# Ordering of the prefetched modulation-weight column loads against the outgoing mLSTM state in a four-layer hybrid diffusion step

A Trainium2 kernel in raw Bass, reviewed for correctness before it was run.

## The reference

~~~python
import jax
import jax.numpy as jnp
from jax import lax
import numpy as np
D_MODEL = 1024
BATCH = 1
SEQ = 128
DEPTH = 4
DEC_BATCH = 1
DEC_SEQ = 128
PAST_LEN = 128
GRID_W = 64
N_MIXERS = 3
N_A = (DEPTH + 2) // 3
N_B = (DEPTH + 1) // 3
N_C = DEPTH // 3
NORM_EPS = 1e-6
D_FF = 256 * ((8 * D_MODEL // 3 + 255) // 256)
FFN_CONV = 3
ML_D_IN = 2 * D_MODEL
ML_HEADS = 4
ML_DK = ML_D_IN // (2 * ML_HEADS)
ML_DV = ML_D_IN // ML_HEADS
ML_CONV = 3
ML_CHUNK = 128
HEAD_DIM = 64
SWA_HEADS = D_MODEL // HEAD_DIM
SWA_KV = SWA_HEADS // 4
SWA_WINDOW = 128
Q_BLOCK = 128
ROPE_BASE = 10000.0
NA_HEADS = D_MODEL // HEAD_DIM
NA_KH = 8
NA_KW = 16
NEG_INF = -1e30
kernel_name = 'hybrid_mlstm_swa_natten_diffusion_step'
def _rmsnorm(x, w):
    xf = x.astype(jnp.float32)
    y = xf * lax.rsqrt(jnp.mean(xf * xf, axis=-1, keepdims=True) + NORM_EPS)
    return (y * w.astype(jnp.float32)).astype(x.dtype)
def _dwconv(x, w, b):
    K, C = w.shape
    y = lax.conv_general_dilated(x, w[:, None, :].astype(x.dtype), window_strides=(1,),
                                 padding=[(K // 2, K // 2)],
                                 dimension_numbers=('NWC', 'WIO', 'NWC'),
                                 feature_group_count=C)
    return y + b.astype(x.dtype)
def _heads(x, n):
    B, T, _ = x.shape
    return x.reshape(B, T, n, -1).transpose(0, 2, 1, 3)
def _unheads(x):
    B, n, T, hd = x.shape
    return x.transpose(0, 2, 1, 3).reshape(B, T, n * hd)
def _split_qkv(h, w, n_q, n_kv):
    qkv = h @ w
    a, b = n_q * HEAD_DIM, (n_q + n_kv) * HEAD_DIM
    return _heads(qkv[..., :a], n_q), _heads(qkv[..., a:b], n_kv), _heads(qkv[..., b:], n_kv)
def _axial_rope(x):
    T, hd = x.shape[2], x.shape[3]
    half = hd // 2
    quarter = half // 2
    pos = jnp.arange(T)
    row = (pos // GRID_W).astype(jnp.float32)
    col = (pos % GRID_W).astype(jnp.float32)
    inv = jnp.power(ROPE_BASE, -jnp.arange(quarter, dtype=jnp.float32) / quarter)
    def rot(xs, p):
        ang = p[:, None] * inv[None, :]
        cos, sin = jnp.cos(ang), jnp.sin(ang)
        x1 = xs[..., :quarter].astype(jnp.float32)
        x2 = xs[..., quarter:].astype(jnp.float32)
        return jnp.concatenate([x1 * cos - x2 * sin, x2 * cos + x1 * sin], axis=-1)
    return jnp.concatenate([rot(x[..., :half], row), rot(x[..., half:], col)], axis=-1).astype(x.dtype)
def _q_blocks(q, n_kv, bs):
    B, H, T, hd = q.shape
    return jnp.moveaxis(q.reshape(B, n_kv, H // n_kv, T // bs, bs, hd), 3, 0)
def _merge_blocks(o):
    nb, B, KV, G, bs, hd = o.shape
    return jnp.moveaxis(o, 0, 3).reshape(B, KV * G, nb * bs, hd)
def _attend(q, parts, sink):
    scale = q.shape[-1] ** -0.5
    logits = []
    for k_, v_, bias in parts:
        s = jnp.einsum('bkgqd,bksd->bkgqs', q, k_).astype(jnp.float32) * scale
        if bias is not None:
            s = s + bias
        logits.append(s)
    if sink is not None:
        logits.append(jnp.broadcast_to(sink.astype(jnp.float32)[None, :, :, None, None],
                                       logits[0].shape[:-1] + (1,)))
    p = jax.nn.softmax(jnp.concatenate(logits, axis=-1), axis=-1)
    out, off = None, 0
    for k_, v_, _ in parts:
        n = k_.shape[2]
        o = jnp.einsum('bkgqs,bksd->bkgqd', p[..., off:off + n].astype(v_.dtype), v_)
        out = o if out is None else out + o
        off += n
    return out
def _ctx_attention(q, k, v, sink):
    qb = _q_blocks(q, k.shape[1], Q_BLOCK)
    o = lax.map(lambda qq: _attend(qq, ((k, v, None),), sink), qb)
    return _merge_blocks(o)
def _swa_latent(q, k, v, k_ctx, v_ctx, sink):
    T = q.shape[2]
    span = Q_BLOCK + 2 * SWA_WINDOW
    pad = ((0, 0), (0, 0), (SWA_WINDOW, SWA_WINDOW), (0, 0))
    kp, vp = jnp.pad(k, pad), jnp.pad(v, pad)
    qb = _q_blocks(q, k.shape[1], Q_BLOCK)
    def block(args):
        qq, j = args
        s = j * Q_BLOCK
        k_loc = lax.dynamic_slice_in_dim(kp, s, span, axis=2)
        v_loc = lax.dynamic_slice_in_dim(vp, s, span, axis=2)
        qpos = s + jnp.arange(Q_BLOCK)
        kpos = s - SWA_WINDOW + jnp.arange(span)
        valid = (jnp.abs(qpos[:, None] - kpos[None, :]) <= SWA_WINDOW) & (kpos[None, :] >= 0) & (kpos[None, :] < T)
        bias = jnp.where(valid, 0.0, NEG_INF).astype(jnp.float32)
        return _attend(qq, ((k_loc, v_loc, bias), (k_ctx, v_ctx, None)), sink)
    o = lax.map(block, (qb, jnp.arange(T // Q_BLOCK)))
    return _merge_blocks(o)
def _na_latent(q, k, v, k_ctx, v_ctx, rpb):
    H, T = q.shape[1], q.shape[2]
    rows = T // GRID_W
    kh = min(NA_KH, rows)
    cq = jnp.arange(GRID_W)
    cs = jnp.clip(cq - NA_KW // 2, 0, GRID_W - NA_KW)
    col_valid = (cq[None, :] >= cs[:, None]) & (cq[None, :] < cs[:, None] + NA_KW)
    dc = jnp.clip(cq[None, :] - cq[:, None], -(NA_KW - 1), NA_KW - 1) + (NA_KW - 1)
    mask = jnp.broadcast_to(col_valid[:, None, :], (GRID_W, kh, GRID_W)).reshape(GRID_W, kh * GRID_W)
    qb = _q_blocks(q, H, GRID_W)
    def block(args):
        qq, r = args
        rs = jnp.clip(r - kh // 2, 0, rows - kh)
        k_loc = lax.dynamic_slice_in_dim(k, rs * GRID_W, kh * GRID_W, axis=2)
        v_loc = lax.dynamic_slice_in_dim(v, rs * GRID_W, kh * GRID_W, axis=2)
        dr = rs + jnp.arange(kh) - r + (NA_KH - 1)
        tab = jnp.take(rpb, dr, axis=1)
        bias = tab[:, :, dc]
        bias = bias.transpose(0, 2, 1, 3).reshape(H, GRID_W, kh * GRID_W).astype(jnp.float32)
        bias = jnp.where(mask[None], bias, NEG_INF)[None, :, None]
        return _attend(qq, ((k_loc, v_loc, bias), (k_ctx, v_ctx, None)), None)
    o = lax.map(block, (qb, jnp.arange(rows)))
    return _merge_blocks(o)
def _mlstm_scan(q, k, v, ig, fg, C0, n0, m0):
    B, NH, T, DK = q.shape
    L = ML_CHUNK
    nc = T // L
    f32 = jnp.float32
    def chunks(a):
        return jnp.moveaxis(a.reshape(a.shape[:2] + (nc, L) + a.shape[3:]), 2, 0)
    qs = chunks(q.astype(f32) * DK ** -0.5)
    ks = chunks(k.astype(f32))
    vs = chunks(v.astype(f32))
    iss = chunks(ig.astype(f32))
    lfs = chunks(jax.nn.log_sigmoid(fg.astype(f32)))
    causal = jnp.tril(jnp.ones((L, L), dtype=bool))
    def step(carry, xs):
        C, n, m = carry
        qc, kc, vc, ic, lfc = xs
        b = jnp.cumsum(lfc, axis=-1)
        a = b + m[..., None]
        D = jnp.where(causal, b[..., :, None] - b[..., None, :] + ic[..., None, :], NEG_INF)
        m_t = jnp.maximum(a, jnp.max(D, axis=-1))
        w_inter = jnp.exp(a - m_t)
        S = jnp.einsum('bhtk,bhsk->bhts', qc, kc) * jnp.exp(D - m_t[..., None])
        num = w_inter[..., None] * jnp.einsum('bhtk,bhkv->bhtv', qc, C) + jnp.einsum('bhts,bhsv->bhtv', S, vc)
        den = w_inter * jnp.einsum('bhtk,bhk->bht', qc, n) + jnp.sum(S, axis=-1)
        h = num / jnp.maximum(jnp.abs(den), jnp.exp(-m_t))[..., None]
        bL = b[..., -1]
        m_new = m_t[..., -1]
        w_C = jnp.exp(bL + m - m_new)
        w_s = jnp.exp(bL[..., None] - b + ic - m_new[..., None])
        C_new = w_C[..., None, None] * C + jnp.einsum('bhs,bhsk,bhsv->bhkv', w_s, kc, vc)
        n_new = w_C[..., None] * n + jnp.einsum('bhs,bhsk->bhk', w_s, kc)
        return (C_new, n_new, m_new), h
    (C, n, m), h = lax.scan(step, (C0.astype(f32), n0.astype(f32), m0.astype(f32)),
                            (qs, ks, vs, iss, lfs))
    h = jnp.moveaxis(h, 0, 2).reshape(B, NH, T, -1)
    return h, C, n, m
def _mlstm_mixer(h, C0, n0, m0, w_up, conv_w, conv_b, w_qk, w_v, w_gate, b_gate, norm_w, skip, w_down):
    B, T, _ = h.shape
    xz = h @ w_up
    x_m, z = xz[..., :ML_D_IN], xz[..., ML_D_IN:]
    x_c = jax.nn.silu(_dwconv(x_m, conv_w, conv_b))
    qk = x_c @ w_qk
    q = _heads(qk[..., :ML_HEADS * ML_DK], ML_HEADS)
    k = _heads(qk[..., ML_HEADS * ML_DK:], ML_HEADS)
    v = _heads(x_m @ w_v, ML_HEADS)
    g = (x_m @ w_gate + b_gate).astype(jnp.float32).reshape(B, T, 2, 2, ML_HEADS).transpose(2, 3, 0, 4, 1)
    h_f, C_f, n_f, m_f = _mlstm_scan(q, k, v, g[0, 0], g[0, 1], C0[:, 0], n0[:, 0], m0[:, 0])
    h_b, C_b, n_b, m_b = _mlstm_scan(jnp.flip(q, 2), jnp.flip(k, 2), jnp.flip(v, 2),
                                     jnp.flip(g[1, 0], 2), jnp.flip(g[1, 1], 2),
                                     C0[:, 1], n0[:, 1], m0[:, 1])
    hs = h_f + jnp.flip(h_b, 2)
    mu = jnp.mean(hs, axis=-1, keepdims=True)
    var = jnp.mean(jnp.square(hs - mu), axis=-1, keepdims=True)
    hn = _unheads((hs - mu) * lax.rsqrt(var + NORM_EPS)).astype(h.dtype) * norm_w
    out = (hn + skip * x_c) * jax.nn.silu(z)
    return (out @ w_down, jnp.stack([C_f, C_b], axis=1), jnp.stack([n_f, n_b], axis=1),
            jnp.stack([m_f, m_b], axis=1))
def _conv_ffn(h, w_up, conv_w, conv_b, w_down):
    u = _dwconv(h @ w_up, conv_w, conv_b)
    g, val = u[..., :D_FF], u[..., D_FF:]
    return (jax.nn.silu(g) * val) @ w_down
def setup_inputs(seed: int = 0) -> dict:
    key = jax.random.key(seed)
    ks = iter(jax.random.split(key, 48))
    def nrm(shape, scale=1.0):
        return jax.random.normal(next(ks), shape, jnp.float32) * scale
    b_i = nrm((N_A, 2, 1, ML_HEADS), 0.1)
    b_f = 3.0 + nrm((N_A, 2, 1, ML_HEADS), 0.5)
    ml_b_gate = jnp.concatenate([b_i, b_f], axis=2).reshape(N_A, 4 * ML_HEADS)
    return {
        'x_prompt': nrm((BATCH, SEQ, D_MODEL)),
        'x_sample': nrm((DEC_BATCH, DEC_SEQ, D_MODEL)),
        'state_mlstm_C': nrm((DEC_BATCH, N_A, 2, ML_HEADS, ML_DK, ML_DV), 0.1),
        'state_mlstm_n': nrm((DEC_BATCH, N_A, 2, ML_HEADS, ML_DK), 0.5),
        'state_mlstm_m': nrm((DEC_BATCH, N_A, 2, ML_HEADS), 1.0),
        'cache_swa_k': nrm((DEC_BATCH, N_B, SWA_KV, PAST_LEN, HEAD_DIM)),
        'cache_swa_v': nrm((DEC_BATCH, N_B, SWA_KV, PAST_LEN, HEAD_DIM)),
        'cache_na_k': nrm((DEC_BATCH, N_C, NA_HEADS, PAST_LEN, HEAD_DIM)),
        'cache_na_v': nrm((DEC_BATCH, N_C, NA_HEADS, PAST_LEN, HEAD_DIM)),
        'c': nrm((DEC_BATCH, D_MODEL)),
        'c_ctx': nrm((D_MODEL,)),
        'ada_w': nrm((DEPTH, D_MODEL, 6 * D_MODEL), 0.5 * D_MODEL ** -0.5),
        'ada_b': nrm((DEPTH, 6 * D_MODEL), 0.02),
        'norm_w': 1.0 + nrm((DEPTH, 2, D_MODEL), 0.02),
        'final_norm_w': 1.0 + nrm((D_MODEL,), 0.02),
        'ffn_w_up': nrm((DEPTH, D_MODEL, 2 * D_FF), D_MODEL ** -0.5),
        'ffn_conv_w': nrm((DEPTH, FFN_CONV, 2 * D_FF), FFN_CONV ** -0.5),
        'ffn_conv_b': nrm((DEPTH, 2 * D_FF), 0.02),
        'ffn_w_down': nrm((DEPTH, D_FF, D_MODEL), D_FF ** -0.5),
        'ml_w_up': nrm((N_A, D_MODEL, 2 * ML_D_IN), D_MODEL ** -0.5),
        'ml_conv_w': nrm((N_A, ML_CONV, ML_D_IN), ML_CONV ** -0.5),
        'ml_conv_b': nrm((N_A, ML_D_IN), 0.02),
        'ml_w_qk': nrm((N_A, ML_D_IN, 2 * ML_HEADS * ML_DK), ML_D_IN ** -0.5),
        'ml_w_v': nrm((N_A, ML_D_IN, ML_HEADS * ML_DV), ML_D_IN ** -0.5),
        'ml_w_gate': nrm((N_A, ML_D_IN, 4 * ML_HEADS), 0.1 * ML_D_IN ** -0.5),
        'ml_b_gate': ml_b_gate,
        'ml_norm_w': 1.0 + nrm((N_A, ML_D_IN), 0.02),
        'ml_skip': 1.0 + nrm((N_A, ML_D_IN), 0.02),
        'ml_w_down': nrm((N_A, ML_D_IN, D_MODEL), ML_D_IN ** -0.5),
        'swa_w_qkv': nrm((N_B, D_MODEL, (SWA_HEADS + 2 * SWA_KV) * HEAD_DIM), D_MODEL ** -0.5),
        'swa_sink': nrm((N_B, SWA_HEADS), 0.5),
        'swa_w_o': nrm((N_B, SWA_HEADS * HEAD_DIM, D_MODEL), (SWA_HEADS * HEAD_DIM) ** -0.5),
        'na_w_qkv': nrm((N_C, D_MODEL, 3 * NA_HEADS * HEAD_DIM), D_MODEL ** -0.5),
        'na_rpb': nrm((N_C, NA_HEADS, 2 * NA_KH - 1, 2 * NA_KW - 1), 0.1),
        'na_w_o': nrm((N_C, NA_HEADS * HEAD_DIM, D_MODEL), (NA_HEADS * HEAD_DIM) ** -0.5),
    }
def reference(x_prompt, x_sample, state_mlstm_C, state_mlstm_n, state_mlstm_m,
              cache_swa_k, cache_swa_v, cache_na_k, cache_na_v, c, c_ctx,
              ada_w, ada_b, norm_w, final_norm_w,
              ffn_w_up, ffn_conv_w, ffn_conv_b, ffn_w_down,
              ml_w_up, ml_conv_w, ml_conv_b, ml_w_qk, ml_w_v, ml_w_gate, ml_b_gate,
              ml_norm_w, ml_skip, ml_w_down,
              swa_w_qkv, swa_sink, swa_w_o,
              na_w_qkv, na_rpb, na_w_o):
    xc, xl = x_prompt, x_sample
    Bp, Bd = xc.shape[0], xl.shape[0]
    sc = jax.nn.silu(c_ctx)
    sl = jax.nn.silu(c)
    C0 = jnp.zeros((Bp, 2, ML_HEADS, ML_DK, ML_DV), jnp.float32)
    n0 = jnp.zeros((Bp, 2, ML_HEADS, ML_DK), jnp.float32)
    m0 = jnp.zeros((Bp, 2, ML_HEADS), jnp.float32)
    new_C, new_n, new_m = [], [], []
    new_sk, new_sv, new_nk, new_nv = [], [], [], []
    for i in range(DEPTH):
        kind, j = i % N_MIXERS, i // N_MIXERS
        mod_c = (sc @ ada_w[i] + ada_b[i]).reshape(6, D_MODEL)
        mod_l = (sl @ ada_w[i] + ada_b[i]).reshape(Bd, 6, 1, D_MODEL)
        hc = _rmsnorm(xc, norm_w[i, 0]) * (1.0 + mod_c[1]) + mod_c[0]
        hl = _rmsnorm(xl, norm_w[i, 0]) * (1.0 + mod_l[:, 1]) + mod_l[:, 0]
        if kind == 0:
            oc, Cf, nf, mf = _mlstm_mixer(hc, C0, n0, m0, ml_w_up[j], ml_conv_w[j], ml_conv_b[j],
                                          ml_w_qk[j], ml_w_v[j], ml_w_gate[j], ml_b_gate[j],
                                          ml_norm_w[j], ml_skip[j], ml_w_down[j])
            ol, _, _, _ = _mlstm_mixer(hl, state_mlstm_C[:, j], state_mlstm_n[:, j], state_mlstm_m[:, j],
                                       ml_w_up[j], ml_conv_w[j], ml_conv_b[j],
                                       ml_w_qk[j], ml_w_v[j], ml_w_gate[j], ml_b_gate[j],
                                       ml_norm_w[j], ml_skip[j], ml_w_down[j])
            new_C.append(Cf)
            new_n.append(nf)
            new_m.append(mf)
        elif kind == 1:
            sink = swa_sink[j].reshape(SWA_KV, SWA_HEADS // SWA_KV)
            q_c, k_c, v_c = _split_qkv(hc, swa_w_qkv[j], SWA_HEADS, SWA_KV)
            oc = _unheads(_ctx_attention(q_c, k_c, v_c, sink)) @ swa_w_o[j]
            q_l, k_l, v_l = _split_qkv(hl, swa_w_qkv[j], SWA_HEADS, SWA_KV)
            ol = _unheads(_swa_latent(_axial_rope(q_l), _axial_rope(k_l), v_l,
                                      cache_swa_k[:, j], cache_swa_v[:, j], sink)) @ swa_w_o[j]
            new_sk.append(k_c)
            new_sv.append(v_c)
        else:
            q_c, k_c, v_c = _split_qkv(hc, na_w_qkv[j], NA_HEADS, NA_HEADS)
            oc = _unheads(_ctx_attention(q_c, k_c, v_c, None)) @ na_w_o[j]
            q_l, k_l, v_l = _split_qkv(hl, na_w_qkv[j], NA_HEADS, NA_HEADS)
            ol = _unheads(_na_latent(q_l, k_l, v_l, cache_na_k[:, j], cache_na_v[:, j], na_rpb[j])) @ na_w_o[j]
            new_nk.append(k_c)
            new_nv.append(v_c)
        xc = xc + mod_c[2] * oc
        xl = xl + mod_l[:, 2] * ol
        hc = _rmsnorm(xc, norm_w[i, 1]) * (1.0 + mod_c[4]) + mod_c[3]
        hl = _rmsnorm(xl, norm_w[i, 1]) * (1.0 + mod_l[:, 4]) + mod_l[:, 3]
        xc = xc + mod_c[5] * _conv_ffn(hc, ffn_w_up[i], ffn_conv_w[i], ffn_conv_b[i], ffn_w_down[i])
        xl = xl + mod_l[:, 5] * _conv_ffn(hl, ffn_w_up[i], ffn_conv_w[i], ffn_conv_b[i], ffn_w_down[i])
    y_prompt = _rmsnorm(xc, final_norm_w)
    y_sample = _rmsnorm(xl, final_norm_w)
    return (y_prompt, y_sample,
            jnp.stack(new_C, axis=1), jnp.stack(new_n, axis=1), jnp.stack(new_m, axis=1),
            jnp.stack(new_sk, axis=1), jnp.stack(new_sv, axis=1),
            jnp.stack(new_nk, axis=1), jnp.stack(new_nv, axis=1))
_drawn_inputs = setup_inputs
def setup_inputs(seed=0):
    import zlib
    import numpy as np
    out = dict(_drawn_inputs(seed))
    spreads = {}
    factors = {'state_mlstm_C': 4.373,
     'state_mlstm_n': 4.839,
     'state_mlstm_m': 4.418,
     'cache_swa_k': 2.861,
     'final_norm_w': 23.882,
     'ffn_conv_b': 15.304,
     'ml_norm_w': 34.855,
     'ml_skip': 24.794,
     'swa_sink': 26.11,
     'na_rpb': 29.408,
     'cache_na_k': 2.683}
    for name, (base, spread) in spreads.items():
        noise = np.random.default_rng([zlib.crc32(name.encode()), seed]).standard_normal(out[name].shape)
        drawn = base * np.exp(spread * noise) if base else spread * noise
        out[name] = jnp.asarray(drawn.astype(out[name].dtype))
    for name, factor in factors.items():
        out[name] = (out[name] * factor).astype(out[name].dtype)
    return out
~~~

## The kernel before

This version failed with a data race:

~~~text
RaceCondition: Single-core race (core 0)
WRITE(column0_101) without proper synchronization with prior op READ(c_stage_69) that updates c_landed to 112, but this WRITE only waited on c_landed >= 96. Both are SDMA packets (numbered per (queue, engine) ring, over the whole run, in the order their producers registered them): prior is packets on HWDGE queue of Activation (qActDynamicHW) engines 0,1,2,3,4,5,6,7,8,9,10,11,12,13,14,15 (#32 on engine 0); current is packets on HWDGE queue of SP (qSPDynamicHW) engines 0,1,2,3,4,5,6,7,8,9,10,11,12,13,14,15 (#108 on engine 0): different DMA queues, and nothing but a waited semaphore orders packet [cut]
Prior Instruction I-13033 : ACT DMACopy wait:S[cn_evac]>=16 out=[dt.float32@out_new_C_set+393216:[[512, 128], [65536, 2], [1, 512]]] in=[dt.float32@c_stage_69_set:[[2048, 128], [512, 2], [1, 512]]] queue=qActDynamicHW mode=Copy oob_is_err=True cce_op=AluOpType.bypass single_packet=False ant_dge_precooked=True  update:S[c_landed]+=16
Current Instruction I-387 :  SP DMACopy out=[dt.float32@column0_101_set:[[1024, 128], [1, 1024]]] in=[dt.float32@in_ada_cols_set:[[1024, 128], [1, 1024]]] queue=qSPDynamicHW mode=Copy oob_is_err=True cce_op=AluOpType.bypass single_packet=False ant_dge_precooked=True  update:S[column0]+=16
~~~

Parts that the change does not touch are left out, as marked.

~~~python
import math
import numpy as np
import concourse.bass as bass
import concourse.mybir as mybir
F32 = mybir.dt.float32
F32R = mybir.dt.float32r
ALU = mybir.AluOpType
ACT = mybir.ActivationFunctionType
AX_X = mybir.AxisListType.X
P = 128
D = 1024
DEPTH = 4
T = 128
NS = 2
TOK = NS * T
KD = D // P
DFF = 2816
FB = 2 * DFF // P
NJ = DFF // 256
DIN = 2 * D
KI = DIN // P
MH = 4
DK = DIN // (2 * MH)
DV = DIN // MH
HD = 64
NH = D // HD
KV = NH // 4
EPS = 1e-6
NEG = -1e30
TILE = 2048
HALF = TILE // 2
RAW = 4
SPL = 4
MIXER = ["mlstm", "swa", "na", "mlstm"]
ML_INDEX = {0: 0, 3: 1}
ADA_TILES = 24
ADA_PHASE = 8
ADA_M = 32
ADA_N = 512
SHIFT1, SCALE1, GATE1, GATE2, SHIFT2, SCALE2 = range(6)
MOD_SOURCE = [0, 1, 2, 5, 3, 4]
_SMALL = [("ident", 128), ("mask_f", 128), ("mask_b", 128), ("na_mask", 128), ("ones", 1), ("cos", 64),
# ... lines 43 to 45 left out
COL = {}
# ... lines 47 to 50 left out
NSMALL = _at
NORM_FILL = {0: (0, 0, 2), **{q: (1, 1, 3) for q in range(1, 2 * DEPTH - 1)}, 1: (0, 1, 4)}
CONV_FILL = {0: 3, 3: 2}
V_FILL = 1
HEAD_FILL = {0: [2, 3, 3, 2], 3: [0, 0, 0, 0]}
FFN_FILL = {2: 1, 3: 1, 4: 1}
NO_FILL = (0, 0, 0)
COLUMN_LAYER = 3
COLUMN_AT = {0: (1, 3, 5, 6, 8), 1: (1, 3, 5, 6, 8), 2: (1, 3, 5, 6, 8, 9)}
COLUMN_UNITS = [(i, t) for i, at in COLUMN_AT.items() for t in at]
WIDE = [r for r in range(2 * DEPTH) if r % 2 or MIXER[r // 2] == "mlstm"]
# ... lines 62 to 122 left out
ORDER = stream_order()
NT = len(ORDER)
POS = {tile: n for n, tile in enumerate(ORDER)}
ADAS = [tile for tile in ORDER if tile[0] == "ada"]
MAIN = [tile for tile in ORDER if tile[0] != "ada"]
INDEX = {tile: n for tiles in (MAIN, ADAS) for n, tile in enumerate(tiles)}
# ... lines 129 to 179 left out
HEAD_ORDER = [4 * g + p // 2 + 2 * (p % 2) for g in range(NH // 4) for p in range(4)]
# ... lines 181 to 234 left out
        "ada_b": ada_b.reshape(DEPTH, P, 3 * ADA_N),
        "w_gate": np.stack([chunked(w["ml_w_gate"][j], 0, KI, 0, 16) for j in range(2)]),
        "rpb": np.ascontiguousarray(rpb.transpose(1, 0, 2)).reshape(T, NH * T),
        "swa_cache": np.concatenate([np.repeat(w[n][0, 0].transpose(1, 0, 2), 2, axis=1).reshape(T, 2 * KV * HD)
                                     for n in ("cache_swa_k", "cache_swa_v")], 1),
        "na_cache": np.concatenate([w["cache_na_k"][0, 0].transpose(1, 0, 2).reshape(T, D),
                                    w["cache_na_v"][0, 0].transpose(1, 0, 2).reshape(T, D)], 1),
    }
OUTPUTS = [("y_prompt", (1, T, D)), ("y_sample", (1, T, D)), ("new_C", (1, 2, 2, MH, DK, DV)),
           ("new_n", (1, 2, 2, MH, DK)), ("new_m", (1, 2, 2, MH)),
           ("swa_k", (1, 1, KV, T, HD)), ("swa_v", (1, 1, KV, T, HD)),
           ("na_k", (1, 1, NH, T, HD)), ("na_v", (1, 1, NH, T, HD))]
def build(nc, io):
    base = (nc.sbuf_base + 63) // 64 * 64
    KB = 1024
    def sb(name, cols, dt, at, rows=P):
        return nc.alloc_sbuf_tensor_at(name, [rows, cols], dt, offset=base + at)
    raw = [sb(f"raw{r}", TILE, F32, 8 * KB * r) for r in range(RAW)]
    spl_hi = [sb(f"spl_hi{r}", HALF, F32R, 32 * KB + 4 * KB * r) for r in range(SPL)]
    spl_lo = [sb(f"spl_lo{r}", HALF, F32R, 48 * KB + 4 * KB * r) for r in range(SPL)]
    x = sb("x", KD * TOK, F32, 64 * KB)
    H = sb("H", 2 * KD * TOK, F32R, 72 * KB)
    rA, rB, rX, rT, rW = 88 * KB, 120 * KB, 152 * KB, 168 * KB, 184 * KB
    A = sb("A", 2 * KI * TOK, F32R, rA)
    A_hi, A_lo = A[:, 0:KI * TOK], A[:, KI * TOK:2 * KI * TOK]
    A_both = A[:, :].rearrange("p (e k t) -> p k e t", e=2, t=TOK)
    B = sb("B", 2 * KI * TOK, F32R, rB)
    B_hi, B_lo = B[:, 0:KI * TOK], B[:, KI * TOK:2 * KI * TOK]
    B_both = B[:, :].rearrange("p (e k t) -> p k e t", e=2, t=TOK)
    XCS = sb("XCS", KI * TOK, F32, rX)
    v = sb("v", NS * DIN, F32, rB)
    ST = sb("ST", MH * TOK, F32, rB + 16 * KB)
    knat = sb("knat", D, F32, rB + 20 * KB)
    c_stage = sb("c_stage", TILE, F32, rB + 24 * KB)
    PT = ST
    stage_a = [rT + 8 * KB, rB + 24 * KB]
    E, Pw, Em, den = ([sb(f"{name}{b}", 2 * TOK, F32, stage_a[b] + 2 * KB * o) for b in range(2)]
                      for o, name in enumerate(("E", "Pw", "Em", "den")))
    qs_hi = sb("qs_hi", 4 * T, F32R, rT + 8 * KB)
    qs_lo = sb("qs_lo", 4 * T, F32R, rT + 10 * KB)
    kw = [sb(f"kw{b}", 2 * DK, F32, rT + 12 * KB + 2 * KB * b) for b in range(2)]
    kw += [kw[0], sb("kw3", 2 * DK, F32, rB + 16 * KB)]
    hn = sb("hn", NS * DV, F32, rW + 4 * KB)
    xa = sb("xa", KD * TOK, F32, rT)
    hf = [sb(f"hf{b}", 2 * TOK, F32, rT + 8 * KB + 2 * KB * b) for b in range(2)]
    sqa = sb("sqa", 2 * TOK, F32, rT + 8 * KB)
    sq = [sb(f"sq{b}", 2 * TOK, F32, rT + 12 * KB + 2 * KB * b) for b in range(2)]
    wg_raw = sb("wg_raw", KI * 16, F32, rT)
    wg_hi = sb("wg_hi", KI * 16, F32R, rT + 1 * KB)
    wg_lo = sb("wg_lo", KI * 16, F32R, rT + 2 * KB)
    Q = sb("Q", KD * TOK, F32, rT)
    K = sb("K", KD * TOK, F32, rT + 8 * KB)
    t1 = [sb(f"t1_{b}", 2 * TOK, F32, rW + 2 * KB * b) for b in range(2)]
    ow = [sb(f"ow{b}", 2 * TOK, F32, rW + 4 * KB + 2 * KB * b) for b in range(2)]
    cond_all = sb("cond_all", NS * D, F32, rB + 12 * KB)
    product = sb("product", D, F32, rB + 20 * KB)
    column = [sb(f"column{b}", D, F32, rB + 24 * KB + 4 * KB * b) for b in range(2)]
    cond_out = nc.dram_tensor("cond_out", (16, P), F32, kind="Internal").ap()
    RB = sb("RB", 2 * TOK, F32, rW)
    RBW = sb("RBW", T, F32, rW + 2 * KB)
    wide = [sb(f"wide{b}", 2 * T, F32, rW + 4 * KB + KB * b) for b in range(2)]
    rows_out = nc.dram_tensor("rows_out", (2, 36, 2 * TOK + T), F32, kind="Internal").ap()
    tg, tv, sg, gt = ([sb(f"{name}{b}", 2 * TOK, F32, rX + 4 * KB * o + 2 * KB * b) for b in range(2)]
                      for o, name in enumerate(("tg", "tv", "sg", "gt")))
    up = [sb(f"up{b}", 2 * TOK, F32, rW + 2 * KB * b) for b in range(3)]
    G = sb("G", 4 * NJ * TOK, F32R, rA)
    qrow = sb("qrow", NS * D, F32, rA)
    krow = sb("krow", NS * D, F32, rA + 8 * KB)
    vrow = sb("vrow", NS * D, F32, rA + 16 * KB)
    rope_t = sb("rope_t", 512, F32, rA + 28 * KB)
    rope_u = sb("rope_u", 512, F32, rA + 30 * KB)
    qT = sb("qT", KD * TOK, F32, rB)
    kT = sb("kT", KD * 3 * T, F32, rB + 8 * KB)
    cache = sb("cache", 2 * D, F32, rB + 20 * KB)
    Ea = [sb("Ea0", 4 * T, F32, rA + 24 * KB), sb("Ea1", 4 * TOK, F32, rB + 28 * KB)]
    Sa = sb("Sa", 4 * TOK, F32, rX)
    PTa = [sb("PTa0", 4 * T, F32, rT + 8 * KB), sb("PTa1", 4 * TOK, F32, rX + 4 * KB)]
    O_hi = sb("O_hi", KD * TOK, F32R, rW)
    O_lo = sb("O_lo", KD * TOK, F32R, rA)
    bias = sb("bias", NH * T, F32, rX + 8 * KB)
    yrow = sb("yrow", NS * D, F32, rA + 8 * KB)
    at = 192 * KB
    def small_sb(name, cols, dt=F32, rows=P):
        nonlocal at
        t = sb(name, cols, dt, at, rows)
        at += (cols * 4 + 63) // 64 * 64
        return t
    small = small_sb("small", NSMALL)
    ada_b = small_sb("ada_b", 3 * ADA_N)
    mod_b = small_sb("mod_b", ADA_N)
    coef_a = small_sb("coef_a", KD * NS)
    coef_b = small_sb("coef_b", KD * NS)
    coef_g = [small_sb(f"coef_g{v}", KD * NS) for v in range(2)]
    cond = small_sb("cond", KD * NS)
    cond_wide = small_sb("cond_wide", KD * ADA_M)
    rstd = small_sb("rstd", NS)
    half_pow = small_sb("half_pow", NS)
    var = small_sb("var", NS)
    bn = small_sb("bn", NS * 6)
    mv = small_sb("mv", NS * 2)
    ccol = small_sb("ccol", NS * 36)
    dots = small_sb("dots", 2 * KD * NS)
    cond_row = small_sb("cond_row", P, rows=16)
    gI, gF, gA, gM, gb, gc, gG = (small_sb(n, TOK) for n in ("gI", "gF", "gA", "gM", "gb", "gc", "gG"))
    g16 = small_sb("g16", TOK)
    gz = small_sb("gz", T)
    m_out = small_sb("m_out", 1)
    n_out = small_sb("n_out", 2 * DK)
    last_e = small_sb("last_e", 2 * MH)
    nsink = small_sb("nsink", NH)
    mx = small_sb("mx", 4)
    nm = small_sb("nm", 4)
    sums = small_sb("sums", 4)
    esink = small_sb("esink", 4)
    rsum = small_sb("rsum", 4)
    credit = small_sb("credit", 8)
    assert base + at <= nc.sbuf_usable_end, (base, at)
    two = [nc.alloc_psum_tensor(f"ps{b}", [P, 1024], F32) for b in range(4)]
    ps = [two[b // 2][:, 512 * (b % 2):512 * (b % 2) + 512] for b in range(8)]
    ACC, UP, ADA_PS, MISC = ps[0:4], ps[4:6], ps[6], ps[7]
    SCORES = (UP[1], MISC)
    UPS = (two[2], two[0], two[1])
    ROWS = (UP[0], UP[1], ADA_PS, ACC[0])
    def sc(name, k=0, n=1, rows=P, r0=0):
        return small[r0:r0 + rows, COL[name] + k:COL[name] + k + n]
    ident = small[:, COL["ident"]:COL["ident"] + P]
    def v3(ap, b):
        return ap.rearrange("p (a b) -> p a b", b=b)
    def halves(u):
        return UPS[u % 3][:, :].rearrange("p (b e t) -> p b e t", e=2, t=TOK)
    def beside(t, g, e):
        return t[:, g * 1024:(g + 1) * 1024].rearrange("p (k e t) -> p k e t", e=2, t=TOK)[:, :, e]
    names = """raw0 raw1 raw2 raw3 hi_done lo_done half_used
        loads x_loaded cond_silu cond_zero cond_done ada_used dot_done column0 column1 condr_landed condr_silu condr_kept conda_landed misc_init
        adab_landed modb_done modT_mm modT_done
        sq_done sqa_done ssq_mm xvar_done pool_chain rstd_done rbc_mm hm_done hf_done hhi_done h_done x_done x_half dve_link
        xm_hi xm_lo t1_done conv_half conv_done xc_done xc_hi xc_lo xcs_done
        wg_landed wg_hi_done wg_done gates_mm g16_done rows_landed row_dve row_act c_mm
        qk_evac qk_sum st_mm st_evac v_evac_a v_evac_d
        rows_kept bc_even bc_odd arg_done e_done em_done qs_done p_done den_mm den_done qs2_done qs_hi_done qs_lo_done pt_done var_done
        root_done hn_done ht_mm hc_done kw_done cn_mm cn_evac n_mm n_evac c_landed n_landed m_done m_landed
        z_silu z_mul z_hi z_lo
        up_hi up_sum tg_done cg_half cg_done tv_done cv_half cv_done sg_done gt_done ghi_done glo_done
        cache_landed bias_landed row_a row_d row_k row_v roped tq_mm tq_a tq_d tk_mm tk_a tk_d kv_landed
        s_mm nm_done exp_done esink_in esink_done rsum_done pn_done pt_mm pt_a pt_d o_mm o_hi o_lo
        xa_done yt_mm yrow_a yrow_d y_landed""".split()
    S = {n: nc.alloc_semaphore(n) for n in names}
    raw_landed = [S[f"raw{r}"] for r in range(RAW)]
    column_landed = [S[f"column{b}"] for b in range(2)]
    def landed(eng, n):
        eng.wait_ge(raw_landed[n % RAW], 16 * (n // RAW + 1))
    def split_hi(act, n, halves=(0, 1)):
        if n >= len(MAIN):
            return
        r = POS[MAIN[n]]
        landed(act, r)
        for h in halves:
            m = 2 * n + h
            if m >= SPL:
                act.wait_ge(S["half_used"], m - SPL + 1)
            act.activation(spl_hi[m % SPL][:, :], raw[r % RAW][:, h * HALF:(h + 1) * HALF],
                           ACT.Copy).then_inc(S["hi_done"], 1)
    def split_lo(dve, n, halves=(0, 1)):
        if n >= len(MAIN):
            return
        r = POS[MAIN[n]]
        for h in halves:
            m = 2 * n + h
            dve.wait_ge(S["hi_done"], m + 1)
            dve.tensor_tensor(spl_lo[m % SPL][:, :], raw[r % RAW][:, h * HALF:(h + 1) * HALF],
                              spl_hi[m % SPL][:, :].bitcast(F32), ALU.subtract).then_inc(S["lo_done"], 1)
    def tile_used(eng, n):
        eng.wait_ge(S["half_used"], 2 * n + 2)
    def pair_used(eng, n0, nk, pair):
        eng.wait_ge(S["half_used"], 2 * n0 + -(-pair_end(pair, nk) // 8))
    def ends_pair(nk, t):
        return [p for p in range(4) if -(-pair_end(p, nk) // 16) == t + 1]
    def o_column(k):
        g = k // 2
        return 512 * (2 * (g % 2) + g // 2) + TOK * (k % 2)
    def out_pairs(t, g, s):
        o = o_column(2 * g)
        return t[:, o:o + 2 * TOK].rearrange("p (a s t) -> p a s t", s=2, t=T)[:, :, s, :]
    def state_queries(h, d=None):
        t = Q[:, 2 * h * TOK:(2 * h + 2) * TOK].rearrange("p (c d t) -> p c d t", c=2, d=2)
        return t if d is None else t[:, :, d, :]
    def y_columns(s, g):
        return yrow[:, s * D + g * TOK:s * D + (g + 1) * TOK]
    class Link:
        def __init__(self, eng, name):
            self.eng, self.sem, self.n = eng, S[name], 0
        def __call__(self, ins):
            ins.then_inc(self.sem, 1)
            self.n += 1
        def wait(self):
            self.eng.wait_ge(self.sem, self.n)
    with nc.Block() as block:
        @block.sync
        def _(sp):
            def column_load(u):
                if u >= 2:
                    sp.wait_ge(S["dot_done"], 2 * u - 2)
                sp.dma_start(column[u % 2][:, :], io["ada_cols"][u]).then_inc(column_landed[u % 2], 16)
            for n in range(RAW):
                sp.dma_start(raw[n][:, :], io["stream"][n]).then_inc(raw_landed[n], 16)
            for n in range(RAW, NT):
                last = ORDER[n - RAW]
                if last[0] == "ada":
                    sp.wait_ge(S["ada_used"], INDEX[last] + 1)
                else:
                    sp.wait_ge(S["lo_done"], 2 * INDEX[last] + 2)
                sp.dma_start(raw[n % RAW][:, :], io["stream"][n]).then_inc(raw_landed[n % RAW], 16)
                if last[0] == "ffn_up" and last[1] in COLUMN_AT and last[2] in (16, 18):
                    column_load(COLUMN_UNITS.index((last[1], COLUMN_AT[last[1]][0])) + (last[2] - 16) // 2)
                if last[0] == "ffn_down" and (last[1], last[2] - 1) in COLUMN_UNITS[:-2]:
                    u = COLUMN_UNITS.index((last[1], last[2] - 1))
                    if COLUMN_UNITS[u + 2][0] == last[1]:
                        column_load(u + 2)
            sp.wait_ge(S["yrow_a"], 2)
            sp.dma_start(io["y_prompt"][0, :, 0:512], yrow[:, 0:512]).then_inc(S["y_landed"], 16)
            sp.wait_ge(S["yrow_d"], 2)
            sp.dma_start(io["y_prompt"][0, :, 512:D], yrow[:, 512:D]).then_inc(S["y_landed"], 16)
            sp.wait_ge(S["yrow_d"], 4)
            sp.dma_start(io["y_sample"][0, :, 512:D], yrow[:, D + 512:2 * D]).then_inc(S["y_landed"], 16)
        @block.tensor
        def _(pe):
            def weights_stationary(n, chunk, k0, bank, first, last, norm=None):
                for h in range(2):
                    m = 2 * n + h
                    pe.wait_ge(S["lo_done"], m + 1)
                    for k in range(4):
                        if norm is not None and k % 2 == 0:
                            pe.wait_ge(S["h_done"], 4 * norm + 2 * h + k // 2 + 1)
                        for b in range(2):
                            c = slice(k * 256 + b * P, k * 256 + b * P + P)
                            w_hi, w_lo = spl_hi[m % SPL][:, c], spl_lo[m % SPL][:, c]
                            x_hi, x_lo = chunk(k0 + 4 * h + k)
                            out = bank[:, b * TOK:(b + 1) * TOK]
                            st = first and h == 0 and b == 0 and k == 0
                            en = last and h == 1 and b == 1 and k == 3
                            pe.matmul(out, w_hi, x_hi, start=st, stop=False, skip_group_check=True)
                            pe.matmul(out, w_hi, x_lo, start=False, stop=False, skip_group_check=True)
                            mm = pe.matmul(out, w_lo, x_hi, start=False, stop=en, skip_group_check=True)
                    mm.then_inc(S["half_used"], 1)
            def queries_keys(n, k0, banks):
                for h in range(2):
                    m = 2 * n + h
                    pe.wait_ge(S["lo_done"], m + 1)
                    for k in range(4):
                        kk = k0 + 4 * h + k
                        blocks = [slice(k * 256 + b * P, k * 256 + b * P + P) for b in range(2)]
                        for b, c in enumerate(blocks):
                            pe.matmul(v3(banks[b][:, :], TOK), spl_hi[m % SPL][:, c], B_both[:, kk], start=kk == 0, stop=False,
                                      skip_group_check=True)
                        for b, c in enumerate(blocks):
                            mm = pe.matmul(banks[b][:, 0:TOK], spl_lo[m % SPL][:, c], B_both[:, kk, 0], start=False,
                                           stop=kk == KI - 1, skip_group_check=True)
                    mm.then_inc(S["half_used"], 1)
            def wide_up(n, banks, norm=None):
                for h in range(2):
                    m = 2 * n + h
                    pe.wait_ge(S["lo_done"], m + 1)
                    for k in range(4):
                        kk = 4 * h + k
                        if norm is not None and k % 2 == 0:
                            pe.wait_ge(S["h_done"], 4 * norm + 2 * h + k // 2 + 1)
                        blocks = [slice(k * 256 + b * P, k * 256 + b * P + P) for b in range(2)]
                        for b, c in enumerate(blocks):
                            pe.matmul(banks[:, b * 512:(b + 1) * 512], spl_hi[m % SPL][:, c], H[:, kk * 512:(kk + 1) * 512],
                                      start=kk == 0, stop=False, skip_group_check=True)
                        for b, c in enumerate(blocks):
                            mm = pe.matmul(banks[:, b * 512:b * 512 + TOK], spl_lo[m % SPL][:, c],
                                           H[:, kk * 512:kk * 512 + TOK], start=False, stop=kk == KD - 1,
                                           skip_group_check=True)
                    mm.then_inc(S["half_used"], 1)
            def rows_stationary(n, chunk, first, last, free=None):
                for h in range(2):
                    m = 2 * n + h
                    pe.wait_ge(S["lo_done"], m + 1)
                    for s in range(NS):
                        if first and h == 0:
                            free(s)
                        a_hi, a_lo = chunk(h, s)
                        for a, parts in ((a_hi, (spl_hi, spl_lo)), (a_lo, (spl_hi,))):
                            for w in parts:
                                for c in range(2):
                                    st = first and h == 0 and a is a_hi and w is spl_hi
                                    en = last and h == 1 and a is a_lo
                                    mm = pe.matmul(ACC[2 * s + c][:, :], a, w[m % SPL][:, c * 512:(c + 1) * 512], start=st,
                                                   stop=en, skip_group_check=True)
                    mm.then_inc(S["half_used"], 1)
            def half_rows(tile, banks, h_base=None):
                t = tile[-1]
                for h in range(2):
                    m = 2 * INDEX[tile] + h
                    pe.wait_ge(S["lo_done"], m + 1)
                    if h_base is not None:
                        pe.wait_ge(S["h_done"], h_base + 2 * t + h + 1)
                    for k in range(2):
                        for s in range(NS):
                            a_hi, a_lo = both_of(H)(4 * t + 2 * h + k, s)
                            for a, w in ((a_hi, spl_hi), (a_hi, spl_lo), (a_lo, spl_hi)):
                                mm = pe.matmul(banks[s][:, :], a, w[m % SPL][:, k * 512:(k + 1) * 512],
                                               start=t == h == k == 0 and a is a_hi and w is spl_hi,
                                               stop=t == h == k == 1 and a is a_lo, skip_group_check=True)
                    mm.then_inc(S["half_used"], 1)
            def project_wide(n0, t, nk, r, rows, chunk, ready):
                for h in range(2):
                    m = 2 * (n0 + t) + h
                    pe.wait_ge(S["lo_done"], m + 1)
                    ready(2 * t + h)
                    for c in range(0, 8, 2):
                        pair, k, _ = unit(16 * t + 8 * h + c, nk)
                        blocks = [slice((c + o) * P, (c + o + 1) * P) for o in range(2)]
                        x_hi, x_lo = chunk(k)
                        st, en = k == 0, k == nk - 1
                        if pair < 3:
                            for o, b in enumerate(blocks):
                                bank = ps[2 * pair + o]
                                pe.matmul(v3(bank[:, :], TOK) if nk == KI else bank[:, :], spl_hi[m % SPL][:, b], rows(k),
                                          start=st, stop=False, skip_group_check=True)
                            for o, b in enumerate(blocks):
                                mm = pe.matmul(ps[2 * pair + o][:, 0:TOK], spl_lo[m % SPL][:, b], x_hi, start=False, stop=en,
                                               skip_group_check=True)
                            continue
                        if k == 0:
                            pe.wait_ge(S["x_done"], 5 * r + 1)
                        for o, b in enumerate(blocks):
                            out = ACC[0][:, o * TOK:(o + 1) * TOK]
                            w_hi, w_lo = spl_hi[m % SPL][:, b], spl_lo[m % SPL][:, b]
                            pe.matmul(out, w_hi, x_hi, start=st and o == 0, stop=False, skip_group_check=True)
                            pe.matmul(out, w_hi, x_lo, start=False, stop=False, skip_group_check=True)
                            mm = pe.matmul(out, w_lo, x_hi, start=False, stop=en and o == 1, skip_group_check=True)
                    mm.then_inc(S["half_used"], 1)
            def project(n0, t, nk, chunk, ready=None, halves=(0, 1)):
                for h in halves:
                    m = 2 * (n0 + t) + h
                    pe.wait_ge(S["lo_done"], m + 1)
                    if ready is not None:
                        ready(2 * t + h)
                    for c in range(8):
                        pair, k, o = unit(16 * t + 8 * h + c, nk)
                        w_hi, w_lo = (w[m % SPL][:, c * P:(c + 1) * P] for w in (spl_hi, spl_lo))
                        x_hi, x_lo = chunk(k)
                        out = ACC[pair][:, o * TOK:(o + 1) * TOK]
                        st, en = k == 0 and o == 0, k == nk - 1 and o == 1
                        pe.matmul(out, w_hi, x_hi, start=st, stop=False, skip_group_check=True)
                        pe.matmul(out, w_hi, x_lo, start=False, stop=False, skip_group_check=True)
                        mm = pe.matmul(out, w_lo, x_hi, start=False, stop=en, skip_group_check=True)
                    mm.then_inc(S["half_used"], 1)
            def ada(i, g):
                phase, k = divmod(g, ADA_PHASE)
                r = POS["ada", i, g]
                if k == 0 and i + phase:
                    pe.wait_ge(S["modT_done"], mod_index(i, phase))
                landed(pe, r)
                for j in range(4):
                    mm = pe.matmul(ADA_PS[32 * j:32 * j + ADA_M, 0:ADA_N], cond_wide[:, k * ADA_M:(k + 1) * ADA_M],
                                   raw[r % RAW][:, j * ADA_N:(j + 1) * ADA_N], start=k == 0, stop=k == ADA_PHASE - 1,
                                   skip_group_check=True)
                mm.then_inc(S["ada_used"], 1)
            adas = iter(ADAS)
            def fill(count):
                for _ in range(count):
                    _, i, g = next(adas)
                    ada(i, g)
            def mod_rows(i, phase):
                pe.wait_ge(S["modb_done"], mod_index(i, phase) + 1)
                for b in range(4):
                    mm = pe.transpose(ADA_PS[:, b * P:(b + 1) * P], mod_b[:, b * P:(b + 1) * P], ident)
                mm.then_inc(S["modT_mm"], 1)
            def col(t, k, s=None):
                o = k * TOK + (0 if s is None else s * T)
                return t[:, o:o + (TOK if s is None else T)]
            def both(hi, lo):
                return lambda k, s=None: (col(hi, k, s), col(lo, k, s))
            def both_of(t):
                return lambda k, s=None: (col(t, 2 * k, s), col(t, 2 * k + 1, s))
            def square_sums(q):
                pe.wait_ge(S["sqa_done"], 3 * (q + 1))
                for s in range(NS):
                    pe.matmul(MISC[:, s:s + 1], sqa[:, s * T:(s + 1) * T], sc("ones"), start=s == 0, stop=False,
                              skip_group_check=True)
                for c in range(2):
                    pe.wait_ge(S["sq_done"], 5 * q + 4 + c)
                    for s in range(NS):
                        mm = pe.matmul(MISC[:, s:s + 1], sq[1][:, c * TOK + s * T:c * TOK + (s + 1) * T], sc("ones"),
                                       start=False, stop=c == 1, skip_group_check=True)
                mm.then_inc(S["ssq_mm"], 1)
            def roots(q):
                pe.wait_ge(S["rstd_done"], q + 1)
                for s in range(NS):
                    mm = pe.matmul(MISC[:, TOK + s * T:TOK + (s + 1) * T], rstd[:, s:s + 1].to_broadcast([P, P]), ident,
                                   start=s == 0, stop=s == 1, skip_group_check=True)
                mm.then_inc(S["rbc_mm"], 1)
            def norm(q):
                before, between, after = NORM_FILL.get(q, NO_FILL)
                late = q == 2 * DEPTH - 1
                if q in (1, 2 * DEPTH - 1):
                    pe.wait_ge(S["x_done"], 5 * (q - 1) + 3)
                    normalisers()
# ... lines 636 to 787 left out
            def attention(i):
                a = i - 1
                nb = 4 if a == 0 else 8
                A, B = (ACC[0], ACC[1]), (UP[1], MISC)
# ... lines 792 to 1050 left out
        def _(act):
# ... lines 1052 to 1254 left out
            def state(j, h, parts=range(4)):
                q = 4 * j + h
                if q:
                    act.wait_ge(S["c_landed"], 32 * q)
                for e in parts:
                    act.wait_ge(S["cn_mm"], 4 * q + e + 1)
                    copy(c_stage[:, e * DV:(e + 1) * DV], ACC[2 + e % 2][:, :], "cn_evac")
                    if e == 3:
                        act.wait_ge(S["cn_evac"], 4 * q + 4)
                        for d in range(2):
                            act.dma_start(io["new_C"][0, j, d, h].rearrange("(c p) v -> p c v", p=P),
                                          v3(c_stage[:, d * HALF:(d + 1) * HALF], DV)).then_inc(S["c_landed"], 16)
            def normalisers(j):
                act.wait_ge(S["n_mm"], j + 1)
# ... lines 1269 to 1491 left out
            act.dma_start(io["y_sample"][0, :, 0:512], yrow[:, D:D + 512]).then_inc(S["y_landed"], 16)
            for name, count in (("y_landed", 4), ("c_landed", 16), ("n_landed", 8), ("m_landed", 4), ("kv_landed", 4)):
                act.wait_ge(S[name], 16 * count)
        @block.vector
# ... lines 1496 to 2164 left out
ROW_ABS, ROW_C, ROW_G, ROW_RB, ROW_DVE = 1, 8, 13, 14, 15
ROW_ACT = 3
MISC_INIT = 9
def kernel(**inputs):
# ... lines 2169 to 2174 left out
    for k, a in arrays.items():
        io[k[3:]] = nc.dram_tensor(k, a.shape, F32, kind="ExternalInput").ap()
    for name, shape in OUTPUTS:
        io[name] = nc.dram_tensor(f"out_{name}", shape, F32, kind="ExternalOutput").ap()
# ... lines 2179 to 2182 left out
~~~

## The change

The kernel computes part of a later layer's modulation on the vector engine while the FFNs of layers 0 to 2 run. For this it streams weight columns from `ada_cols` into two 4 KB buffers in the upper part of region B. Those buffers share their bytes with `c_stage`, from which layer 0's new mLSTM states are sent to DRAM. The change makes the sync engine hold the first column load until every state store of layer 0 has landed, so that both buffers are free when the loads begin.

~~~diff
--- before.py
+++ after.py
@@ -431,8 +431,10 @@
     with nc.Block() as block:
         @block.sync
         def _(sp):
             def column_load(u):
+                if u == 0:
+                    sp.wait_ge(S["c_landed"], 32 * MH)
                 if u >= 2:
                     sp.wait_ge(S["dot_done"], 2 * u - 2)
                 sp.dma_start(column[u % 2][:, :], io["ada_cols"][u]).then_inc(column_landed[u % 2], 16)
             for n in range(RAW):
~~~

## The check

The check is the build for the chip, then a run in the instruction-level simulator with its race detector on. The run must end, and the outputs must be finite and agree with the reference within bounds. The ways it can end:

A. it passes
B. a data race: two accesses to the same memory (SBUF, PSUM or DRAM) that nothing orders, a PSUM bank conflict among them
C. a semaphore race: a wait that different increments can meet, or an increment or clear that is not ordered with a wait and can change what the wait sees
D. deadlock or hang: instructions wait on each other for ever, whether the build finds the cycle, the simulator stops, or the run times out
E. NaN or inf turns up in an output or on the way
F. wrong values: finite, but they differ from the reference by more than the check allows
G. a read of memory that was never written or still holds another tile's data, or an access out of bounds
H. the build refuses the kernel: no space, an operand or instruction that the hardware rules do not allow, or a check of the builder such as low-precision accumulation
I. the chip stops the program with an error

## The review, before the run

**The overlap, riskiest first.** `c_stage` lies at `rB + 24 * KB` and is TILE fp32 wide, which is 8 KB. `column[0]` is the 4 KB at `rB + 24 * KB` and `column[1]` is the 4 KB at `rB + 28 * KB`. Each column buffer therefore covers exactly one direction's half of `c_stage`, the source of one store to `new_C`. The earlier failure was `column0` overwriting the d = 0 half of head 3. Nothing stronger than `c_landed >= 96` was known there, and that came through ACT's `act.wait_ge(S["c_landed"], 32 * q)` at q = 3.

**Count.** `state` issues two DMAs per head, each adding 16. Layer 0 has q = 0..3, so it makes eight DMAs and a total of 128. The new wait is `32 * MH` = 128. The racing store brings the count to 112 and its d = 1 sibling brings it to 128. No other layer-0 store uses this semaphore: the final wait of `16 * 16` = 256 matches 16 stores over two mLSTM layers. At 128 every store must have landed, so partial increments from two DMAs in flight cannot meet the wait early.

**The other buffer.** Only `u == 0` waits. `column_load(1)` comes later in the same SP program, at `last[2]` = 18 rather than 16, so it inherits the order. No new state is staged in layers 1 and 2. Layer 3 stages again but loads no columns.

**Older users of these bytes.** `E1`, `Pw1`, `Em1` and `den1` occupy the same 8 KB. Head 3's `c_stage` writes must already follow their accesses. The stores follow those writes through `cn_evac >= 16`, and the column loads now follow the stores. `G` is 44 KB from `rA`, so it ends at `rB + 12 * KB`, where `cond_all` begins. It does not reach the columns.

**Deadlock.** SP reaches the wait after issuing the raw tile that replaces ffn_up 16 of layer 0. ACT issues both head-3 stores back to back after one `cn_evac` wait. The old report shows that head's first store registered before the column write, so neither store waits on anything SP sends later. The wait can be met.

**Semaphore race.** Counts above 128 need layer 3, whose weights SP streams after this wait. The wait and the later increments are ordered.

**Column reuse.** `2 * u - 2` equals two `dot_done` increments for each of units 0 to u-2, and unit u-2 is the previous user of `column[u % 2]`. In layer 0, u = 2, 3, 4 load after ffn_down 2, 4, 6. Units 5, 6 and 10, 11 start the next two layers, and u = 12..15 follow ffn_down 2, 4, 6, 7. Each of the 16 units is loaded once.

**Later layers.** `Ea1` covers `column[1]`. The full NA cache (2048 columns from `rB + 20 * KB`) covers `product` and `column[0]`. Attention reads come before ffn_up 16 on their engines, and the `lo_done` wait carries that order through the `hi_done` and `half_used` chain. The cache load for layer 2 must come after layer 1's last dot products. Its issue point is not shown.

**Shapes, build, numerics.** The change adds one wait on an existing semaphore, with no new instruction form, space or arithmetic. The DMA shapes are unchanged.

**Least trusted place.** The reloads of `cond_all` and `cache` into region B deserve the least trust. They are asynchronous writes whose guards are in omitted lines, and the earlier run stopped before the later ones. The visible DMA-read hazard in the column region is `c_stage` alone, and that is now closed.

Chances: A 74%, B 13%, C 2%, D 3%, E 1%, F 4%, G 1%, H 1%, I 1%.

Forecast: A.

## The result

The version passed the check. It also gave the right result on a Trainium2 chip.

## Why

**The overlap.** `c_stage` occupies 8 KB from `rB + 24 * KB`. `column[0]` and `column[1]` are 4 KB each, at `rB + 24 * KB` and `rB + 28 * KB`. Each column buffer therefore covers one direction's half of `c_stage`, and ACT sends those halves to `new_C` in separate DMAs. A column load is thus a write into bytes that a state store may still be reading, on a different DMA queue.

**What the earlier run decides.** The race report names the store that was not ordered. Its offset 393216 is 3 × 131072, which is j = 0, d = 0, h = 3. That store takes `c_landed` to 112, while the column write could rely only on 96. The figure 96 is `act.wait_ge(S["c_landed"], 32 * q)` at q = 3, which ACT passes before staging head 3. It covers heads 0 to 2 and says nothing of head 3.

**What closes it.** The change is one wait before unit 0, `sp.wait_ge(S["c_landed"], 32 * MH)`, which is 128. Layer 0 issues 4 heads × 2 directions × 16 = 128, so the value is reached only when all eight stores have fully landed. No increment beyond those can help to meet it early, because ACT itself waits for 128 (`32 * q` at q = 4) before it stages layer 3's first head. With that single wait added, the race is gone and the run passes.

**The second buffer.** Unit 1 has no wait of its own. It is called at `last[2]` = 18, after unit 0 at 16, in the same SP program, so it inherits the order. From u = 2 on, `sp.wait_ge(S["dot_done"], 2 * u - 2)` guards reuse; the figure fits two increments per unit for units 0 to u-2. The increments themselves are in lines left out.

**Why it does not hang.** On ACT, both head-3 stores follow one wait, `act.wait_ge(S["cn_evac"], 4 * q + 4)`. On SP, the new wait stands after the load that replaces ffn_up tile 16 of layer 0. In the earlier run, the head-3 store was registered before the column write. It therefore needed nothing that SP issues after that point, and its sibling has no further wait.

**Small slips that would break it (not run).**
- A wait for 112 would look like "the d = 0 store is done", but both head-3 stores are in flight on one semaphore. The Trainium skill, page "DMA: Bandwidth & Descriptors", says each DMA raises its semaphore piecemeal from several engines, so part of each store could fill the count.
- The test `if u == 1` would leave unit 0 exactly as in the earlier run.
- A wait for all 16 stores, 256, would hang. Half of them belong to layer 3, whose weights SP streams after the wait.

**What is not settled.** Several orders in the upper part of region B rest on lines left out: the guards of the `cond_all` and `cache` loads, the reads of `Ea1`, and layer 3's return to `c_stage` and `stage_a[1]` after the last column dot products. The passing run with the race detector reports no fault there, but the lines shown do not say which wait does the work. What the added wait costs in time is not shown either.

## On a chip

The simulator's DMA timing need not match the chip's, so a pass does not by itself show in what order stores and loads on different queues finish there; this version's right result on a Trainium2 chip is one run there. The order should not depend on timing, because the Trainium skill, page "DMA: Bandwidth & Descriptors", states that the order a kernel author has between DMAs is the completion semaphore, whose full count means that the data has landed, and the code now waits for that full count.

## The review in hindsight

The forecast was right. The deciding step was the count: eight stores of 16 make 128, and "No other layer-0 store uses this semaphore", checked against the final wait for 256. Using the order in the old race report to rule out a hang was also sound, since it shows head 3's first store being issued with nothing from SP past that point.

There is one real gap. The review says "Layer 3 stages again but loads no columns" and stops there. Staging is also a write, so layer 3's `c_stage` and `E1` writes must come after the last reads of the column buffers. That reverse direction was never named, though the shared offsets show that it exists. The passing run reports no fault there, though the lines shown do not say which wait orders it.

The semaphore-race argument leaned on layer 3's weights arriving later. That reason is right: it puts the later increments after SP's wait. ACT's own wait at q = 4, `32 * q` = 128, in the lines shown, answers a different question: no later store can help to fill the count. By itself it does not order the later increments after SP's wait.

## What to carry to other kernels

When a buffer shares its bytes with the source of an outgoing DMA and the next writer is a DMA on a different queue, that writer needs a wait on the outgoing DMA's completion, not merely on the engine work that filled the source. Set the wait at the total of every store issued on that semaphore so far, because a lower value on a semaphore shared by stores in flight can be met by parts of several. Among the things still to check are that no later increment can reach the value early, that the awaited stores need nothing the waiting engine issues after the wait, and that later writers of the shared bytes follow the new buffer's last reads.
